# A change to a kernel

A Trainium2 kernel in Tile. Each change is traced through the code before it is run; then its result is given, and at the end why.

## The inputs

From the reference program:

~~~python
D_MODEL = 2048
BATCH = 1
SEQ = 256
DEPTH = 1
N_META = 16
BLOCK_Q = 128
ATT_HEAD_DIM = 64
ATT_V_DIM = 2 * ATT_HEAD_DIM
ATT_WIDTH = D_MODEL // 2
N_ATT_HEADS = ATT_WIDTH // ATT_V_DIM
CONV_WIDTH = D_MODEL // 2
CONV_K = 3
N_BRANCH = 2
QK_WIDTH = N_ATT_HEADS * 2 * ATT_HEAD_DIM
IN_WIDTH = 3 * QK_WIDTH + 3 * CONV_WIDTH
D_FF = ((8 * D_MODEL // 3 + 255) // 256) * 256
RMS_EPS = 1e-6
NEG_INF = -1e30
kernel_name = "hybrid_diffattn_shortconv_macaron"
_drawn_inputs = setup_inputs
def setup_inputs(seed: int = 0) -> dict:
    key = jax.random.key(seed)
    ks = jax.random.split(key, 24)
    D, F = D_MODEL, D_FF
    def nrm(k, shape, scale):
        return jax.random.normal(k, shape, jnp.float32) * scale
    def gain(k, shape):
        return 1.0 + 0.02 * jax.random.normal(k, shape, jnp.float32)
    return {
        "x": nrm(ks[0], (BATCH, SEQ, D), 1.0),
        "meta_tokens": nrm(ks[1], (N_META, D), 1.0),
        "norm_ffn1": gain(ks[2], (DEPTH, D)),
        "ffn1_w_gu": nrm(ks[3], (DEPTH, D, 2 * F), D ** -0.5),
        "ffn1_w_down": nrm(ks[4], (DEPTH, F, D), F ** -0.5),
        "norm_mix": gain(ks[5], (DEPTH, D)),
        "w_in": nrm(ks[6], (DEPTH, D, IN_WIDTH), D ** -0.5),
        "conv_w": nrm(ks[7], (DEPTH, CONV_K, CONV_WIDTH), CONV_K ** -0.5),
        "lambda_q1": nrm(ks[8], (DEPTH, ATT_HEAD_DIM), 0.1),
        "lambda_k1": nrm(ks[9], (DEPTH, ATT_HEAD_DIM), 0.1),
        "lambda_q2": nrm(ks[10], (DEPTH, ATT_HEAD_DIM), 0.1),
        "lambda_k2": nrm(ks[11], (DEPTH, ATT_HEAD_DIM), 0.1),
        "subln": gain(ks[12], (DEPTH, ATT_V_DIM)),
        "w_branch": nrm(ks[13], (DEPTH, N_BRANCH, ATT_WIDTH, D), ATT_WIDTH ** -0.5),
        "w_gate": nrm(ks[14], (DEPTH, D, N_BRANCH * D), D ** -0.5),
        "w_out": nrm(ks[15], (DEPTH, D, D), D ** -0.5),
        "norm_ffn2": gain(ks[16], (DEPTH, D)),
        "ffn2_w_gu": nrm(ks[17], (DEPTH, D, 2 * F), D ** -0.5),
        "ffn2_w_down": nrm(ks[18], (DEPTH, F, D), F ** -0.5),
        "norm_final": gain(ks[19], (D,)),
    }
def setup_inputs(seed=0):
    import zlib
    import numpy as np
    out = dict(_drawn_inputs(seed))
    spreads = {}
    factors = {'norm_ffn1': 5.104,
     'norm_mix': 2.727,
     'lambda_k1': 8.0,
     'lambda_q2': 8.0,
     'subln': 8.0,
     'norm_ffn2': 8.0,
     'norm_final': 2.911}
    for name, (base, spread) in spreads.items():
        noise = np.random.default_rng([zlib.crc32(name.encode()), seed]).standard_normal(out[name].shape)
        drawn = base * np.exp(spread * noise) if base else spread * noise
        out[name] = __import__('jax').numpy.asarray(drawn.astype(out[name].dtype))
    for name, factor in factors.items():
        out[name] = (out[name] * factor).astype(out[name].dtype)
    return out
~~~

## The kernel

This version passes the check below. Parts that the changes do not touch are left out, as marked.

~~~python
import math
from contextlib import ExitStack
import concourse.bass as bass
import concourse.tile as tile
from concourse import mybir
from concourse._compat import with_exitstack
from concourse.masks import make_identity
F32 = mybir.dt.float32
F32R = mybir.dt.float32r
AF = mybir.ActivationFunctionType
ALU = mybir.AluOpType
AX = mybir.AxisListType
P = 128
D = 2048
SEQ = 256
NMETA = 16
T = SEQ + NMETA
F = 5632
DC = D // P
GC = 4
GW = GC * P
W2 = D // 2
NH = 8
HD = 64
EPS = 1e-6
NEG = -1e30
LAM_INIT = 0.8 - 0.6 * math.exp(-0.3 * 0)
KB = 2
W_BUFS = 3
SCRATCH = 4096
N_EV = 8
ST_BUFS = 8
N_ACT = 28
EVICT_AT = 1
WARM = 3
# ... lines 36 to 42 stand in the diff
SHORT = "DDDSDS"
STEP = 6
SQUARES = {2: (0, 1), 4: (2, 3), 6: (4, 5), 8: (6, 7, 8), 10: (9, 10, 11), 12: (12, 13), 14: (14, 15)}
@with_exitstack
def decoder_layer(ctx: ExitStack, tc: tile.TileContext, t, out):
    nc = tc.nc
    const = ctx.enter_context(tc.tile_pool(name="const", bufs=1))
    wpool = ctx.enter_context(tc.tile_pool(name="w", bufs=W_BUFS))
    apool = ctx.enter_context(tc.tile_pool(name="a", bufs=N_ACT))
    tmp = ctx.enter_context(tc.tile_pool(name="tmp", bufs=2))
    spill = ctx.enter_context(tc.tile_pool(name="spill", bufs=1, space=bass.MemoryType.DRAM))
    psum = ctx.enter_context(tc.tile_pool(name="ps", bufs=8, space=bass.MemoryType.PSUM))
    def bank(name):
        return psum.tile([P, 512], F32, tag="acc", name=name)
    def wide(shape, name):
        return tmp.tile(shape, F32, tag="wide", bufs=3, name=name)
    def raw_tile(name):
        return wpool.tile([P, 2, GW], F32, tag="st", bufs=ST_BUFS, name=name)
    def ev(shape, name):
        return tmp.tile(shape, F32, tag="ev", bufs=N_EV, name=name)
    class Chain:
        def __init__(self, engine):
            self.engine, self.last = engine, None
        def __getattr__(self, name):
            f = getattr(self.engine, name)
            def run(*a, **k):
                r = f(*a, **k)
                if self.last is not None:
                    tc.add_manual_dep(
                        r.ins,
                        self.last.name,
                        mybir.DependencyInfo(mybir.DependencyClass.NoSync, mybir.DependencyReason.DATA),
                        reason="chain",
                    )
                self.last = r.ins
                return r
            return run
    sync = Chain(nc.sync)
    ident = const.tile([P, P], F32, name="ident")
    make_identity(nc, ident)
    act1, pe = Chain(nc.scalar), Chain(nc.tensor)
    x = t["x"][0]
    xm = [apool.tile([NMETA, W2], F32, tag="act", name=f"xm{q}") for q in range(2)]
    xin = [[apool.tile([P, W2], F32, tag="act", name=f"xin{q}{i}") for i in range(2)] for q in range(2)]
    grow = const.tile([DC, P], F32, name="grow")
    def load_x(f0, f1):
        q = f0 // W2
        for i in range(2):
            sync.dma_start(out=xin[q][i][:, f0 - q * W2 : f1 - q * W2], in_=x[i * P : (i + 1) * P, f0:f1])
    def load_xm(f0, f1):
        q = f0 // W2
        act1.dma_start(out=xm[q][:, f0 - q * W2 : f1 - q * W2], in_=t["meta_tokens"][:, f0:f1])
    ones = const.tile([P, P], F32, name="ones")
    nc.vector.memset(ones, 1.0)
    idle = wide([P, WARM_COLS], "idle")
    nc.vector.memset(idle, 1.0)
    load_x(0, KB * P)
    load_xm(0, GW)
    act1.dma_start(out=grow, in_=t["norm_ffn1"][0].rearrange("(c p) -> c p", p=P))
    act1.mul(ones[:, 0:1], ones[:, 0:1], 1.0)
    load_xm(GW, W2)
    load_xm(W2, D)
    warm = bank("warm")
    gp = bank("gp")
    def keep_warm(n):
        pe.matmul(warm[:, :n], ident, idle[:, :n], start=True, stop=True)
    for _ in range(WARM):
        keep_warm(WARM_COLS)
    pe.transpose(gp[:, :DC], grow, ident[:DC, :DC])
    NV = 2 * DC + 3 * NH + 1
    vrows = const.tile([NV, P], F32, name="vrows")
    G_MIX, G_FFN2, G_CONV, G_SUB = 0, DC, 2 * DC, NV - 1
    def load_gain(g0, src):
        sync.dma_start(out=vrows[g0 : g0 + DC, :], in_=src.rearrange("(c p) -> c p", p=P))
    lamv = const.tile([P, 4, HD], F32, name="lamv")
    def load_vectors():
        load_gain(G_MIX, t["norm_mix"][0])
        load_gain(G_FFN2, t["norm_ffn2"][0])
        sync.dma_start(
            out=vrows[G_CONV:G_SUB, :], in_=t["conv_w"][0].rearrange("k (c p) -> (k c) p", p=P)
        )
        sync.dma_start(out=vrows[G_SUB:NV, :], in_=t["subln"])
        for i, n in enumerate(("lambda_q1", "lambda_k1", "lambda_q2", "lambda_k2")):
            sync.dma_start(out=lamv[:, i, :], in_=t[n][0:1, :].to_broadcast([P, HD]))
    mask = const.tile([P, T], F32, name="mask")
    nc.vector.memset(mask, 0.0)
    nc.gpsimd.affine_select(
        out=mask[:, T - P :],
        in_=mask[:, T - P :],
        compare_op=ALU.is_ge,
        fill=NEG,
        base=0,
        pattern=[[-1, P]],
        channel_multiplier=1,
    )
    gain1 = const.tile([P, DC], F32, name="gain1")
    nc.vector.tensor_copy(gain1, gp[:, :DC])
    vec = const.tile([P, NV], F32, name="vec")
    def col(i):
        return vec[:, i : i + 1]
    lam = const.tile([P, 1], F32, name="lam")
    subg = const.tile([P, 1], F32, name="subg")
    def make_vec():
        vp = bank("vp")
        nc.tensor.transpose(vp[:, :NV], vrows, ident[:NV, :NV])
        nc.vector.tensor_copy(vec, vp[:, :NV])
    def make_lam():
        lprod = tmp.tile([P, 2, HD], F32, tag="lprod", bufs=1, name="lprod")
        nc.vector.tensor_mul(lprod, lamv[:, 0:4:2, :], lamv[:, 1:4:2, :])
        ldot = const.tile([P, 2], F32, name="ldot")
        nc.vector.tensor_reduce(out=ldot, in_=lprod, axis=AX.X, op=ALU.add)
        lexp = const.tile([P, 2], F32, name="lexp")
        nc.scalar.activation(lexp, ldot, AF.Exp)
        nc.vector.tensor_sub(lam, lexp[:, 0:1], lexp[:, 1:2])
        nc.vector.tensor_scalar_add(lam, lam, LAM_INIT)
        nc.vector.tensor_scalar_mul(subg, col(G_SUB), 1.0 - LAM_INIT)
    sF = [apool.tile([P, GC, T], F32, tag="act", name=f"s{g}") for g in range(DC // GC)]
    def s(c, t0, t1=T):
        return sF[c // GC][:, c % GC, t0:t1]
    class Act:
        def __init__(self, name, chunks, width):
            self.width = width
            self.tiles = [
                apool.tile([P, 2, 2, width], F32R, tag="act", name=f"{name}{g}") for g in range(chunks // 2)
            ]
        def both(self, c, t0, t1):
            return self.tiles[c // 2][:, c % 2, :, t0:t1]
        def part(self, c, lo, t0, t1):
            return self.tiles[c // 2][:, c % 2, lo, t0:t1]
    def split(act, g, src):
        for k in range(2):
            tl, f = act.tiles[2 * g + k], src[:, 2 * k : 2 * k + 2, :]
            nc.scalar.copy(out=tl[:, :, 0, :], in_=f)
            nc.vector.tensor_sub(tl[:, :, 1, :], f, tl[:, :, 0, :].bitcast(F32))
    def gain_split(h, c, gain, act=nc.scalar, dve=nc.vector):
        w = h.width
        hi, lo = h.part(c, 0, 0, w), h.part(c, 1, 0, w)
        act.mul(hi, s(c, T - w), gain)
        dve.scalar_tensor_tensor(
            out=lo, in0=s(c, T - w), scalar=gain, in1=hi.bitcast(F32), op0=ALU.mult, op1=ALU.subtract
        )
    class Norm:
        def __init__(self, n0, name):
            self.n0, self.name, self.ssq, self.act, self.dve = n0, name, None, nc.scalar, nc.vector
        def add(self, c):
            first = self.ssq is None
            if first:
                self.ssq = tmp.tile([P, T], F32, tag="ssq", name="ssq")
            sq = self.ssq if first else tmp.tile([P, T], F32, tag="sq", name="sq")
            self.act.activation(sq[:, self.n0 :], s(c, self.n0), AF.Square)
            if not first:
                self.last = self.dve.tensor_add(self.ssq[:, self.n0 :], self.ssq[:, self.n0 :], sq[:, self.n0 :])
        def end(self):
            n0 = self.n0
            ps = bank("ssq_ps")
            nc.tensor.matmul(ps[:, n0:T], ones, self.ssq[:, n0:], start=True, stop=True)
            ms = tmp.tile([P, T], F32, tag="ms", bufs=1, name="ms")
            nc.vector.tensor_scalar(ms[:, n0:], ps[:, n0:T], 1.0 / D, EPS, op0=ALU.mult, op1=ALU.add)
            self.rstd = tmp.tile([P, T], F32, tag="rstd", name="rstd")
            rsqrt(self.rstd[:, n0:], ms[:, n0:], [P, T - n0], self.name)
        def end_tok(self):
            ms = const.tile([P, 2], F32, name="tms" + self.name)
            for i in range(2):
                ps = bank("ssq_ps")
                nc.tensor.matmul(
                    ps[:, :1], self.ssq[:, NMETA + i * P : NMETA + (i + 1) * P], ones[:, 0:1], start=True, stop=True
                )
                nc.vector.tensor_scalar(ms[:, i : i + 1], ps[:, :1], 1.0 / D, EPS, op0=ALU.mult, op1=ALU.add)
            self.rtok = const.tile([P, 2], F32, name="rtok" + self.name)
            rsqrt(self.rtok, ms, [P, 2], "t" + self.name)
    def rsqrt(out_, ms, shape, name):
        a = tmp.tile([P, T], F32, tag="rsa", bufs=1, name="rsa" + name)[:, : shape[1]]
        nc.scalar.activation(a, ms, AF.Sqrt)
        nc.vector.reciprocal(out_, a)
        nc.vector.tensor_mul(a, out_, out_)
        nc.vector.tensor_mul(a, a, ms)
        nc.vector.tensor_scalar(a, a, -0.5, 1.5, op0=ALU.mult, op1=ALU.add)
        nc.vector.tensor_mul(out_, out_, a)
    class Store:
        def __init__(self):
            self.units, self.kept, self.count, self.v = [], {}, -DC // KB, None
        def want(self, w, r0, c0, c1):
            key = (w.tensor.name, r0, c0)
            self.kept[key] = [spill.tile([P, 2 * GW], F32, name=f"sums{len(self.kept)}{n}") for n in "ab"]
            self.units.append((w, r0, c0, c1, self.kept[key]))
        def get(self, w, r0, c0):
            return self.kept.get((w.tensor.name, r0, c0))
        def tick(self):
            n = self.count % STEP
            self.count += 1
            if self.count <= 0:
                return
            if n == 0 and self.units:
                w, r0, c0, c1, _ = self.units[0]
                self.v = [raw_tile(n) for n in ("ur", "un")]
                for tl, cq in zip(self.v, (c0, c1)):
                    nc.sync.dma_start(
                        out=tl, in_=w[r0 : r0 + 2 * P, cq : cq + GW].rearrange("(c p) f -> p c f", p=P)
                    )
            if n == STEP // 2 and self.v:
                kept = self.units.pop(0)[-1]
                (r, x), self.v = self.v, None
                ta, tb = raw_tile("ua"), raw_tile("ub")
                added(nc.vector, r, x, ta, tb)
                for tl, to in zip((ta, tb), kept):
                    nc.gpsimd.dma_start(out=to, in_=tl.rearrange("p c f -> p (c f)"))
    def added(v, r, x, ta, tb):
        v.tensor_add(ta[:, 0, :], r[:, 0, :], x[:, 0, :])
        v.tensor_add(ta[:, 1, :], x[:, 1, :], x[:, 0, :])
        v.tensor_add(tb[:, 0, :], ta[:, 0, :], x[:, 1, :])
        v.tensor_add(tb[:, 1, :], tb[:, 0, :], r[:, 1, :])
    store = Store()
    pending = []
    side = []
    def linear(act, chunks, w, k0, c0, t0, t1, name, evict, before=None, side_at=(5, 9, 13), evict_at=EVICT_AT):
        n = t1 - t0
        kb = KB
        acc = [bank(f"{name}_{j}") for j in range(GC)]
        for b in range(0, len(chunks), kb):
            blk = chunks[b : b + kb]
            r0 = (k0 + blk[0]) * P
            wh = wpool.tile([P, kb, GW], F32R, tag="wh", name="wh")
            wl = wpool.tile([P, kb, GW], F32R, tag="wl", name="wl")
            m = len(blk)
            sw = raw_tile("st")[:, :m, :]
            src = w[r0 : r0 + m * P, c0 : c0 + GW].rearrange("(c p) f -> p c f", p=P)
            if before is not None:
                before.block(blk, src, sw, wh, wl)
            else:
                nc.sync.dma_start(out=sw, in_=src)
                nc.scalar.copy(out=wh[:, :m, :], in_=sw)
                nc.vector.tensor_sub(wl[:, :m, :], sw, wh[:, :m, :].bitcast(F32))
                store.tick()
            for i, c in enumerate(blk):
                first, last = b + i == 0, b + i == len(chunks) - 1
                for j in range(GC):
                    a, f = acc[j][:, :n], slice(j * P, (j + 1) * P)
                    if 2 * n <= 512:
                        nc.tensor.matmul(acc[j][:, : 2 * n], wh[:, i, f], act.both(c, t0, t1), start=first, stop=False)
                        continue
                    nc.tensor.matmul(a, wh[:, i, f], act.part(c, 0, t0, t1), start=first, stop=False)
                    nc.tensor.matmul(a, wh[:, i, f], act.part(c, 1, t0, t1), start=False, stop=False)
                    nc.tensor.matmul(a, wl[:, i, f], act.part(c, 0, t0, t1), start=False, stop=last)
                if 2 * n <= 512 and i == len(blk) - 1:
                    for k, ck in enumerate(blk):
                        for j in range(GC):
                            nc.tensor.matmul(
                                acc[j][:, :n], wl[:, k, j * P : (j + 1) * P], act.part(ck, 0, t0, t1),
                                start=False, stop=last and k == i,
                            )
                if before is not None and b + i == 0:
                    before.between()
# ... lines 295 to 300 left out
    def total(ps, n):
        if 2 * n > 512:
            return ps[:, :n]
        b = ev([P, SEQ], "half")
# ... lines 305 to 312 left out
    def gate_up(h, half, w_gu, norm, n0, before=None):
        n = T - n0
        m = Act("m", len(half) * GC, n)
        for gi, g in enumerate(half):
            sg = wide([P, GC, T], "sg")
            def gate(pg, sg=sg):
                rstd = norm.rstd[:, n0:]
                for j in range(GC):
                    gs = ev([P, 2, T], "gs")
# ... lines 322 to 330 left out
            linear(h, list(range(DC)), w_gu, 0, g * GW, 0, n, "pg", gate, before=before)
            before = None
            linear(h, list(range(DC)), w_gu, 0, F + g * GW, 0, n, "pu", up)
# ... lines 334 to 349 left out
    class Pairs:
        def __init__(self, name, kinds):
            self.kinds, self.tiles, self.f = kinds, [], {}
            for g, kind in enumerate(kinds):
                if kind == "D":
# ... lines 355 to 359 left out
        def part(self, c, lo, i):
            g, k = c // 2, c % 2
            if self.kinds[g] == "S":
# ... lines 363 to 374 left out
        def gained(self, c, gain):
            g, k = c // 2, c % 2
            if self.kinds[g] == "D":
# ... lines 378 to 391 left out
        def turned(self, g, mt, k):
            pt = bank("mt_ps")
            mixed = self.kinds[g] == "S"
# ... lines 395 to 409 left out
        def __init__(self, prep, products, room, after=()):
# ... lines 411 to 414 left out
        wh = wpool.tile([P, 2, GW], F32R, tag="wh", name="wh")
        wl = wpool.tile([P, 2, GW], F32R, tag="wl", name="wl")
        return wh, wl
    def cast(wt, sw):
        nc.scalar.copy(out=wt[0][:, : sw.shape[1], :], in_=sw)
    def rest(wt, sw):
        m = sw.shape[1]
        dve.tensor_sub(wt[1][:, :m, :], sw, wt[0][:, :m, :].bitcast(F32))
    class Mixed:
        def __init__(self, act, pairs, w, k0, c0, c1, name, evict, steps=(), hold=0):
            self.act, self.w, self.k0, self.c0, self.c1, self.name = act, w, k0, c0, c1, name
            self.kinds = ["D" if hold else act.kinds[g] for g in pairs]
            self.banks, self.count = {}, {}
            for kind in self.kinds:
                for n in ("C11", "C12", "C21") + (("D22",) if kind == "D" else ("P1", "P5", "P6", "P7")):
                    self.count[n] = self.count.get(n, 0) + (6 if kind == "D" else 3)
            self.whole = dict(self.count)
            self.slots = []
            for n, g in enumerate(pairs):
                if self.kinds[n] == "D":
                    self.direct(g, n >= len(pairs) - hold)
                else:
                    self.mixed(g, n > 0 and self.kinds[n - 1] == "D")
# ... lines 438 to 444 left out
            if "S" not in self.kinds:
# ... lines 446 to 453 left out
        def load(self, g, k):
            st = raw_tile("st")
            rows, c0, c1 = self.rows(g, k, 1), self.c0, self.c1
            if c1 == c0 + GW:
                nc.sync.dma_start(out=st.rearrange("p q f -> p (q f)"), in_=rows[:, 0, c0 : c0 + 2 * GW])
            else:
                for q, cq in enumerate((c0, c1)):
                    nc.sync.dma_start(out=st[:, q, :], in_=rows[:, 0, cq : cq + GW])
            return st
        def product(self, n, lhs, wh, wl, f0=0, f1=GW):
# ... lines 464 to 495 left out
        def mixed(self, g, after_direct):
# ... lines 497 to 499 left out
            kept = store.get(self.w, (self.k0 + 2 * g) * P, self.c0)
            def load():
                r, x = v["sr"], v["sx"] = raw_tile("sr"), raw_tile("sx")
                nc.sync.dma_start(out=r, in_=self.rows(g)[:, :, self.c0 : self.c0 + GW])
                if kept is None:
                    nc.sync.dma_start(out=x, in_=self.rows(g)[:, :, self.c1 : self.c1 + GW])
            def adds():
                r, x = v["sr"], v["sx"]
                ta = v["ta"] = raw_tile("ta")
                if kept is None:
# ... lines 510 to 513 left out
            def adds2():
                r, x, ta = v["sr"], v["sx"], v["ta"]
                tb = v["tb"] = raw_tile("tb")
                if kept is None:
# ... lines 518 to 522 left out
            early = kept is None and after_direct
# ... lines 524 to 573 left out
        slots = [x for l in linears for x in l.slots]
        for n in range(ahead):
            slots[n].prep()
        for n, slot in enumerate(slots):
# ... lines 578 to 590 left out
    class Plain:
        def __init__(self, act, w, c0, name, evict, steps=()):
            self.acc, self.slots = [], []
            st = {}
            def prep(b):
                sw = raw_tile("st")
                nc.sync.dma_start(
                    out=sw, in_=w[b * P : (b + 2) * P, c0 : c0 + GW].rearrange("(c p) f -> p c f", p=P)
# ... lines 599 to 602 left out
            def products(b):
# ... lines 604 to 611 left out
                for i, j, f in blocks:
                    nc.tensor.matmul(
                        self.acc[j][:, :SEQ], wl[:, i, f], act.part(b + i, 0, 0, SEQ),
                        start=False, stop=b + i == DC - 1,
                    )
            for b in range(0, DC, 2):
# ... lines 618 to 622 left out
    class Evict:
        def copies(self, B):
            self.q1, self.q5 = ev([P, GW], "q1"), ev([P, GW], "q5")
            nc.scalar.copy(out=self.q1, in_=B["P1"])
            nc.scalar.copy(out=self.q5, in_=B["P5"])
    class Parts:
        def __init__(self, act, off, kinds, name=""):
            self.act, self.off, self.kinds, self.f = act, off, kinds, {}
            self.tiles = {
                g: apool.tile([P, 2, 4, P], F32R, tag="act", name=f"{name}{g}")
                for g, kind in enumerate(kinds)
                if kind == "S"
# ... lines 635 to 641 left out
        def gained(self, c, gain):
            g, k = c // 2, c % 2
            if self.kinds[g] == "D":
# ... lines 645 to 652 left out
    class Gates(Evict):
        def __init__(self, to):
            self.to = to
        def soon(self, B):
            self.q5d, self.w = ev([P, GW], "q5d"), ev([P, GW], "w")
            dve.tensor_add(self.q5d, B["D22"], self.q5)
            dve.tensor_sub(self.w, B["P6"], self.q1)
        def late(self, B):
            q1, q5, q5d, w, to = self.q1, self.q5, self.q5d, self.w, self.to
            to.make()
            w2 = ev([P, GW], "w2")
# ... lines 664 to 683 left out
    class Branch:
        def __init__(self, gates, onto):
            self.gates, self.onto = gates, onto
        def late(self, B):
# ... lines 688 to 693 left out
            if self.onto is not None:
# ... lines 695 to 698 left out
    class Gated(Evict):
        def __init__(self, gi, norm, mt):
            self.gi, self.norm, self.mt = gi, norm, mt
        def soon(self, B):
            self.q5d, self.w = ev([P, GW], "q5d"), ev([P, GW], "w")
            dve.tensor_add(self.q5d, B["D22"], self.q5)
            dve.tensor_sub(self.w, B["P6"], self.q1)
        def late(self, B):
# ... lines 707 to 709 left out
            w2, g0, g1, u0 = [ev([P, GW], n) for n in ("w2", "g0", "g1", "u0")]
# ... lines 711 to 725 left out
    class Added(Evict):
# ... lines 727 to 731 left out
        def soon(self, B):
            self.w = ev([P, GW], "w")
            self.plus(1, 1, B["D22"])
            dve.tensor_sub(self.w, B["P6"], self.q1)
        def late(self, B):
            q1, q5, w = self.q1, self.q5, self.w
            w2 = ev([P, GW], "w2")
# ... lines 739 to 753 left out
    h1 = Act("h1", DC, T)
    norm1 = Norm(0, "1")
    class First:
        def __init__(self):
            self.act, self.dve = act1, Chain(nc.vector)
            self.pt = {}
            norm1.act, norm1.dve = self.act, self.dve
        def hi(self, c):
            self.act.mul(h1.part(c, 0, 0, T), self.pt[c][:, :T], gain1[:, c : c + 1])
        def lo(self, c):
            self.dve.scalar_tensor_tensor(
                out=h1.part(c, 1, 0, T), in0=self.pt[c][:, :T], scalar=gain1[:, c : c + 1],
                in1=h1.part(c, 0, 0, T).bitcast(F32), op0=ALU.mult, op1=ALU.subtract,
            )
        def kept(self, c):
            if c % 2 == 0:
                self.act.copy(out=s(c, 0), in_=self.pt[c][:, :T])
            else:
                self.dve.tensor_copy(s(c, 0), self.pt[c][:, :T])
        def turned(self, c):
            pt = bank("pt")
            q, cs = c // NH, slice(c % NH * P, (c % NH + 1) * P)
            pe.transpose(pt[:, :NMETA], xm[q][:, cs], ident[:NMETA, :NMETA])
            for i in range(2):
                pe.transpose(pt[:, NMETA + i * P : NMETA + (i + 1) * P], xin[q][i][:, cs], ident)
            self.pt[c] = pt
        def whole(self, cs, squares=()):
            for f in (self.hi, self.lo):
                for c in cs:
                    f(c)
            for c in cs[1:]:
                self.kept(c)
            for c in squares:
                norm1.add(c)
            for c in cs[:1]:
                self.kept(c)
        def begin(self, src, sw, wh, wl):
            for c in range(KB):
                sync.dma_start(out=sw[:, c, :], in_=src[:, c, :])
            load_x(KB * P, GW)
            for c in range(KB):
                self.turned(c)
                if c == 0:
                    keep_warm(P)
                self.hi(c)
                self.act.copy(out=wh[:, c, :], in_=sw[:, c, :])
                self.lo(c)
                self.dve.tensor_sub(wl[:, c, :], sw[:, c, :], wh[:, c, :].bitcast(F32))
            for c in range(KB):
                self.kept(c)
        def between(self):
            for c in (2, 3):
                self.turned(c)
            self.whole((2, 3))
        def block(self, blk, src, sw, wh, wl):
            c = blk[0]
            if c == 0:
                self.begin(src, sw, wh, wl)
                return
            sync.dma_start(out=sw, in_=src)
            if c in (2, 4, 6):
                load_x(c // 2 * GW, (c // 2 + 1) * GW)
            if c == 8:
                load_vectors()
            self.act.copy(out=wh, in_=sw)
            self.dve.tensor_sub(wl, sw, wh.bitcast(F32))
            new = [k for k in (c + 2, c + 3) if k < DC]
            for k in new:
                self.turned(k)
            self.whole(new, SQUARES[c])
            if c < DC - 2:
                return
            end = norm1.end
            pending.append(end)
            side.append(make_vec)
            def lam_step():
                with tc.issue_after(norm1.last.ins):
                    make_lam()
            side.append(lam_step)
    w_gu, w_down = t["ffn2_w_gu"][0], t["ffn2_w_down"][0]
    thirds = [list(range(0, 4)), list(range(4, 8)), list(range(8, ng))]
# ... lines 835 to 840 stand in the diff
            for k in in_store(HALF, range(8)):
                store.want(w_gu, 2 * k * P, g * GW, F + g * GW)
        kinds, order = (TURNED, ORDER) if whole else (SHORT, range(6))
        for u in range(2 if whole else 1):
            for k in in_store(kinds, order):
                store.want(w_down, (third[0] * GC + 2 * k) * P, u * W2, u * W2 + GW)
    before1 = First()
    h2 = Act("h2", DC, T)
    norm2 = Norm(0, "2")
    hg = Parts(h2, NMETA, MIXED, "hg")
    kept_s = [spill.tile([P, GC * T], F32, name=f"kept{g}") for g in range(DC // GC)]
    def after1(c):
        gain_split(h2, c, col(G_MIX + c))
        norm2.add(c)
        hg.gained(c, col(G_MIX + c))
        if c % GC == GC - 1:
            g = c // GC
            nc.gpsimd.dma_start(out=kept_s[g], in_=sF[g].rearrange("p c t -> p (c t)"))
        if c == DC - 1:
            side.append(norm2.end)
            side.append(norm2.end_tok)
    for half in halves:
        m = gate_up(h1, half, t["ffn1_w_gu"][0], norm1, 0, before1 if half is halves[0] else None)
        for c in range(0, DC, GC):
            def down(pd, c=c, final=half is halves[-1]):
                for j in range(GC):
                    nc.vector.scalar_tensor_tensor(
                        out=s(c + j, 0), in0=pd[j][:, :T], scalar=0.5, in1=s(c + j, 0), op0=ALU.mult, op1=ALU.add
                    )
                    if final:
                        after1(c + j)
            linear(m, list(range(len(half) * GC)), t["ffn1_w_down"][0], half[0] * GC, c * P, 0, T, "pd", down)
    w_in, w_gate, w_out = t["w_in"][0], t["w_gate"][0], t["w_out"][0]
    w_br = t["w_branch"][0]
    allk = list(range(DC))
    qT, kT = [None, None], [None, None]
    vA = apool.tile([NMETA, NH, P], F32, tag="act", name="vA")
    vN = [apool.tile([P, 2, GC, P], F32, tag="act", name=f"vN{g}") for g in range(2)]
    oN = [apool.tile([P, 2, GC, P], F32, tag="act", name=f"oN{g}") for g in range(2)]
    osq = const.tile([P, 2, NH], F32, name="osq")
    def qk_evict(dst, g, n0, nm):
        def f(ps):
            tl = apool.tile([P, GC, T - n0], F32, tag="act", name=f"{nm}T{g}")
            for j in range(GC):
                nc.vector.tensor_mul(tl[:, j, :], total(ps[j], T - n0), norm2.rstd[:, n0:])
            dst[g] = tl
        return f
    def v_evict(g):
        def f(ps):
            vt = wide([P, GC, T], "vt")
            for j in range(GC):
                nc.vector.tensor_mul(vt[:, j, :], ps[j][:, :T], norm2.rstd)
            steps = []
            def meta():
                pa = bank("pa")
                for j in range(GC):
                    nc.tensor.transpose(pa[:NMETA, j * P : (j + 1) * P], vt[:, j, :NMETA], ident)
                nc.vector.tensor_copy(vA[:, g * GC : (g + 1) * GC, :].rearrange("p c v -> p (c v)"), pa[:NMETA, :])
            def real(i):
                pv = bank("pv")
                for j in range(GC):
                    nc.tensor.transpose(pv[:, j * P : (j + 1) * P], vt[:, j, NMETA + i * P : NMETA + (i + 1) * P], ident)
                nc.scalar.copy(out=vN[g][:, i, :, :].rearrange("p c v -> p (c v)"), in_=pv)
            def all_():
                meta()
                real(0)
                real(1)
            side.insert(0, all_)
        return f
    class Unit:
        def __init__(self, h, qt):
            self.h, self.qt, self.g, self.j = h, qt, h // GC, h % GC
        def scores(self):
            qt, g, j = self.qt, self.g, self.j
            nk = NMETA + (qt + 1) * P
            sc = ev([P, 2, T], "sc")
            for c in range(2):
                rows = slice(c * HD, (c + 1) * HD)
                ps = bank("sc_ps")
                nc.tensor.matmul(
                    ps[:, :nk], qT[g][rows, j, qt * P : (qt + 1) * P], kT[g][rows, j, :nk], start=True, stop=True
                )
                nc.vector.scalar_tensor_tensor(
                    out=sc[:, c, :nk], in0=ps[:, :nk], scalar=HD**-0.5, in1=mask[:, T - nk :], op0=ALU.mult, op1=ALU.add
                )
            mx = tmp.tile([P, 2], F32, tag="mx", name="mx")
            nc.vector.tensor_reduce(out=mx, in_=sc[:, :, :nk], axis=AX.X, op=ALU.max, negate=True)
            sm = tmp.tile([P, 2], F32, tag="sm", name="sm")
            for c in range(2):
                nc.scalar.activation(
                    sc[:, c, :nk], sc[:, c, :nk], AF.Exp, bias=mx[:, c : c + 1], accum_out=sm[:, c : c + 1]
                )
            rs = tmp.tile([P, 2], F32, tag="rs", name="rs")
            nc.vector.reciprocal(rs, sm)
            nc.vector.tensor_mul(rs[:, 1:2], rs[:, 1:2], lam)
            nc.vector.tensor_scalar_mul(sc[:, 1, :nk], sc[:, 1, :nk], rs[:, 1:2])
            nc.vector.scalar_tensor_tensor(
                out=sc[:, 0, :nk], in0=sc[:, 0, :nk], scalar=rs[:, 0:1], in1=sc[:, 1, :nk], op0=ALU.mult, op1=ALU.subtract
            )
            self.sc = sc
        def turn(self):
            qt, sc = self.qt, self.sc
            pa = bank("aT")
            nc.tensor.transpose(pa[:NMETA, 2 * P : 3 * P], sc[:, 0, :NMETA], ident)
            for i in range(qt + 1):
                nc.tensor.transpose(pa[:, i * P : (i + 1) * P], sc[:, 0, NMETA + i * P : NMETA + (i + 1) * P], ident)
            ab = ev([P, 3, P], "ab")
            self.aA, self.aB = ab[:NMETA, 2, :], ab[:, :2, :]
            nc.scalar.copy(out=self.aA, in_=pa[:NMETA, 2 * P : 3 * P])
            nc.scalar.copy(
                out=self.aB[:, : qt + 1, :].rearrange("p i k -> p (i k)"), in_=pa[:, : (qt + 1) * P]
            )
        def values(self):
            h, qt, g, j = self.h, self.qt, self.g, self.j
            po = bank("po")
            nc.tensor.matmul(po[:, :P], self.aA, vA[:, h, :], start=True, stop=False)
            for i in range(qt + 1):
                nc.tensor.matmul(po[:, :P], self.aB[:, i, :], vN[g][:, i, j, :], start=False, stop=i == qt)
            nc.vector.tensor_copy(oN[g][:, qt, j, :], po[:, :P])
            junk = tmp.tile([P, P], F32, tag="junk", bufs=1, name="junk")
            nc.scalar.activation(junk, oN[g][:, qt, j, :], AF.Square, accum_out=osq[:, qt, h : h + 1])
    ya = Act("ya", NH, SEQ)
    ors = const.tile([P, 2 * NH], F32, name="ors")
    def att_norm():
        oms = const.tile([P, 2 * NH], F32, name="oms")
        nc.vector.tensor_scalar(
            oms, osq.rearrange("p a b -> p (a b)"), 1.0 / P, EPS, op0=ALU.mult, op1=ALU.add
        )
        rsqrt(ors, oms, [P, 2 * NH], "o")
    yf = [None, None]
    def att_out(h):
        def f():
            g, j = h // GC, h % GC
            if j == 0:
                yf[g] = wide([P, GC, SEQ], "yf")
            pt = bank("yt")
            for qt in range(2):
                o = oN[g][:, qt, j, :]
                nc.vector.tensor_scalar_mul(o, o, ors[:, qt * NH + h : qt * NH + h + 1])
                nc.tensor.transpose(pt[:, qt * P : (qt + 1) * P], o, ident)
            nc.vector.tensor_scalar_mul(yf[g][:, j, :], pt[:, :SEQ], subg)
            if j == GC - 1:
                split(ya, g, yf[g])
        return f
    for g in range(2):
        linear(h2, allk, w_in, 0, W2 + g * GW, 0, T, "k", qk_evict(kT, g, 0, "k"))
        linear(h2, allk, w_in, 0, g * GW, NMETA, T, "q", qk_evict(qT, g, NMETA, "q"))
        linear(h2, allk, w_in, 0, 2 * W2 + g * GW, 0, T, "v", v_evict(g))
        if g == 0:
            units = [Unit(h, qt) for h in range(NH) for qt in range(2)]
            def att_step(i):
                def f():
                    if 0 <= i - 2 < len(units):
                        units[i - 2].values()
                    if 0 <= i - 1 < len(units):
                        units[i - 1].turn()
                    if i < len(units):
                        units[i].scores()
                return f
            side.extend(att_step(i) for i in range(len(units) + 2))
            side.append(att_norm)
            side.extend(att_out(h) for h in range(NH))
    n0 = NMETA - 2
    nu = T - n0
    yc = Act("yc", NH, SEQ)
    for g in range(2):
        cg = wide([P, GC, T], "cg")
        yv = apool.tile([P, GC, SEQ], F32, tag="act", name=f"yv{g}")
        def c_evict(ps, cg=cg):
            for j in range(GC):
                nc.vector.tensor_mul(cg[:, j, :nu], ps[j][:, :nu], norm2.rstd[:, n0:])
                nc.vector.tensor_mul(cg[:, j, :nu], cg[:, j, :nu], norm2.rstd[:, n0:])
        def u_evict(ps, cg=cg, yv=yv, g=g):
            for j in range(GC):
                nc.vector.tensor_mul(cg[:, j, :nu], ps[j][:, :nu], cg[:, j, :nu])
                taps = [col(G_CONV + k * NH + g * GC + j) for k in range(3)]
                nc.vector.tensor_scalar_mul(yv[:, j, :], cg[:, j, 0:SEQ], taps[0])
                for k in (1, 2):
                    nc.vector.scalar_tensor_tensor(
                        out=yv[:, j, :], in0=cg[:, j, k : k + SEQ], scalar=taps[k], in1=yv[:, j, :],
                        op0=ALU.mult, op1=ALU.add,
                    )
        def b_evict(ps, yv=yv, g=g):
            for j in range(GC):
                nc.vector.tensor_mul(yv[:, j, :], yv[:, j, :], norm2.rstd[:, NMETA:])
                nc.vector.tensor_mul(yv[:, j, :], total(ps[j], SEQ), yv[:, j, :])
            split(yc, g, yv)
        linear(h2, allk, w_in, 0, 4 * W2 + g * GW, n0, T, "c", c_evict)
        linear(h2, allk, w_in, 0, 5 * W2 + g * GW, n0, T, "u", u_evict)
        linear(h2, allk, w_in, 0, 3 * W2 + g * GW, NMETA, T, "b", b_evict)
    def side_step():
        if side:
            side.pop(0)()
    linears = []
    mg = Act("mg", DC, SEQ)
    def mg_back(g, v, k):
        pt = bank("mg_ps")
        q = k // 2
        for c in range(2):
            for i in range(2):
                nc.tensor.transpose(
                    pt[:, (2 * c + i) * P : (2 * c + i + 1) * P],
                    v.tiles[q][:, i, (2 * (k % 2) + c) * P : (2 * (k % 2) + c + 1) * P],
                    ident,
                )
        tl, f = mg.tiles[g], pt.rearrange("p (c t) -> p c t", c=2)
        nc.scalar.copy(out=tl[:, :, 0, :], in_=f)
        todo.insert(0, lambda: dve.tensor_sub(tl[:, :, 1, :], f, tl[:, :, 0, :].bitcast(F32)))
    def fetch_s():
        for g in range(DC // GC):
            sF[g] = apool.tile([P, GC, T], F32, tag="act", name=f"sb{g}")
            nc.gpsimd.dma_start(out=sF[g].rearrange("p c t -> p (c t)"), in_=kept_s[g])
    backs = []
    for dd in range(2):
        d0 = dd * W2
        g1, g0 = Values(True), Values(False)
        steps = list(zip((4, 4, 5, 5), backs))
        if dd == 0:
            steps = [(at, side_step) for at in (1, 1, 2, 2, 3, 3, 4, 4, 5, 5)]
        linears.append(Mixed(hg, range(DC // 2), w_gate, 0, D + d0, D + d0 + GW, "g", Gates(g1), steps))
        linears.append(
            Mixed(Parts(yc, 0, "DDDD"), range(4), w_br[1], 0, d0, d0 + GW, "z", Branch(g1, None))
        )
        linears.append(Mixed(hg, range(DC // 2), w_gate, 0, d0, d0 + GW, "g", Gates(g0)))
        linears.append(
            Mixed(
                Parts(ya, 0, "DDDD"), range(4), w_br[0], 0, d0, d0 + GW, "z", Branch(g0, g1),
                [(0, fetch_s)] if dd else (),
            )
        )
        backs = [lambda v=g1, k=k, dd=dd: mg_back(4 * dd + k, v, k) for k in range(4)]
    h3 = Pairs("h3", HALF)
    norm3 = Norm(NMETA, "3")
    sT = [[apool.tile([P, W2], F32, tag="act", name=f"sT{i}{q}") for q in range(2)] for i in range(2)]
    def turn(d, i):
        pt = bank("st_ps")
        for j in range(GC):
            nc.tensor.transpose(pt[:, j * P : (j + 1) * P], s(d * GC + j, NMETA + i * P, NMETA + (i + 1) * P), ident)
        nc.scalar.copy(out=sT[i][d // 2][:, d % 2 * GW : (d % 2 + 1) * GW], in_=pt)
    for d in range(D // GW):
        def o_evict(ps, d=d):
            for j in range(GC):
                c = d * GC + j
                for k in range(2):
                    nc.vector.tensor_add(s(c, NMETA), ps[j][:, k * SEQ : (k + 1) * SEQ], s(c, NMETA))
                h3.gained(c, col(G_FFN2 + c))
                norm3.add(c)
            if d == D // GW - 1:
                side.insert(0, norm3.end_tok)
            side.extend(lambda d=d, i=i: turn(d, i) for i in range(2))
        steps = [(at, side_step) for at in (3, 5, 6)]
        if d == 0:
            steps = [(0, drain), (1, backs[0]), (1, backs[1]), (1, drain), (2, backs[2]), (2, backs[3]), (2, drain)]
        linears.append(Plain(mg, w_out, d * GW, "o", o_evict, steps))
    gfin = [apool.tile([P, W2], F32, tag="act", name=f"gfin{q}") for q in range(2)]
    fss = const.tile([P, 2, 2 * 2], F32, name="fss")
    pre = const.tile([P, 2], F32, name="pre")
    froot = const.tile([P, 1], F32, name="froot")
    def begin(i):
        ssq = const.tile([P, 1], F32, name=f"fssq{i}")
        dve.tensor_reduce(out=ssq, in_=fss[:, i, :3], axis=AX.X, op=ALU.add)
        dve.tensor_scalar(pre[:, i : i + 1], ssq, 1.0 / D, EPS, op0=ALU.mult, op1=ALU.add)
    def root(i):
        fms, fr, a = [const.tile([P, 1], F32, name=f"{n}{i}") for n in ("fms", "fr", "fa")]
        dve.tensor_scalar(fms, fss[:, i, 3:4], 1.0 / D, pre[:, i : i + 1], op0=ALU.mult, op1=ALU.add)
        nc.scalar.activation(a, fms, AF.Sqrt)
        dve.reciprocal(fr, a)
        dve.scalar_tensor_tensor(out=a, in0=fr, scalar=fr, in1=fms, op0=ALU.mult, op1=ALU.mult)
        dve.tensor_scalar(a, a, -0.5, 1.5, op0=ALU.mult, op1=ALU.add)
        dve.tensor_mul(fr, fr, a)
        return fr
    def finish(i, parts, fr, act_parts):
        for k in (3, 0, 2, 1):
            y = parts[k]
# ... lines 1115 to 1123 left out
    def load_gfin():
        for q in range(2):
            nc.gpsimd.dma_start(
                out=gfin[q],
                in_=t["norm_final"][q * W2 : (q + 1) * W2].rearrange("(o d) -> o d", o=1).to_broadcast([P, W2]),
            )
    for third in thirds:
        kinds, order = (TURNED, ORDER) if len(third) == GC else (SHORT, range(6))
        m = Pairs("m", kinds)
        for gi, g in enumerate(third):
            mt = {}
            steps = list(zip(LATER_AT, turns))
            if third is thirds[0] and gi == 0:
                steps += [(at, side_step) for at in range(2, 14)]
            linears.append(
                Mixed(h3, range(DC // 2), w_gu, 0, g * GW, F + g * GW, "pg", Gated(gi, norm3, mt), steps)
            )
            turns = [lambda m=m, gi=gi, mt=mt, k=k: m.turned(2 * gi + k, mt["mt"], k) for k in range(2)]
        final = third is thirds[-1]
        for u in range(2):
            def after(i, q, u=u, final=final):
# ... lines 1145 to 1152 left out
                y = ev([P, GW], "y") if u else v
# ... lines 1154 to 1185 left out
            linears.append(
                Mixed(
                    m, order, w_down, third[0] * GC, u * W2, u * W2 + GW, "pd",
# ... lines 1189 to 1193 left out
_INS = [
    "x", "meta_tokens", "norm_ffn1", "ffn1_w_gu", "ffn1_w_down", "norm_mix", "w_in", "conv_w", "lambda_q1",
    "lambda_k1", "lambda_q2", "lambda_k2", "subln", "w_branch", "w_gate", "w_out", "norm_ffn2", "ffn2_w_gu",
    "ffn2_w_down", "norm_final",
]
def kernel(**inputs):
# ... lines 1200 to 1204 left out
    for name in _INS:
        a = _np.ascontiguousarray(inputs[name])
        arrays[f"in_{name}_dram"] = a
        args[name] = nc.dram_tensor(f"in_{name}_dram", a.shape, mybir.dt.from_np(a.dtype), kind="ExternalInput").ap()
    out = nc.dram_tensor("out_dram", (1, SEQ, D), F32, kind="ExternalOutput").ap()
# ... lines 1210 to 1213 left out
~~~

## The check

Each version is built for the chip and then run in the instruction-level simulator with its race detector on. The run must end, and the outputs must be finite and agree with the reference within bounds. A version can fail by a data race, a semaphore race, a deadlock, NaN or inf, wrong values, a read of memory that it has not written, or a refusal by the build. The simulator fills memory that was never written with NaN and refuses most reads of bytes that still belong to an earlier tile. Tile gives a tile its slot at its first write; tiles of one tag take their slots in the order in which the code first writes them, while other ready work may be reordered; a deadlock over slots is found when the kernel is built.

## Change 1, to the kernel above

~~~diff
--- before.py
+++ after.py
@@ -36,7 +36,7 @@
 WARM_COLS = 256
 HOLD = 3
 LATER_AT = (4, 5)
-MIXED = "DDDSDSDS"
+MIXED = "DSDSDSDS"
 HALF = "DDDDSSSS"
 TURNED = "DSDSDSDS"
 ORDER = (0, 2, 4, 6, 1, 3, 5, 7)
@@ -835,6 +835,8 @@
     def in_store(kinds, order):
         at = [g for g in order if kinds[g] == "S"]
         return [g for n, g in enumerate(at) if n or len(at) < 4]
+    for c0 in range(0, 2 * D, W2):
+        store.want(t["w_gate"][0], 2 * MIXED.index("S") * P, c0, c0 + GW)
     for third in thirds:
         whole = len(third) == GC
         for g in third:
~~~

### Trace

1. Hunk 1 changes `MIXED` from "DDDSDSDS" to "DSDSDSDS". Group 1 (chunks 2, 3) becomes S in `hg = Parts(h2, NMETA, MIXED, "hg")` and in the four gate `Mixed` linears. It touches one more "act" tile of `[P, 2, 4, P]` and the order in which "acc" banks are opened. Hunk 2 adds four `store.want` calls on `w_gate`, hence eight DRAM tiles and four more units at the front of `store.units`.

2. Do the new keys match the reader? `MIXED.index("S")` is 1, so r0 = 256, and c0 runs over 0, 1024, 2048, 3072. The reader asks for `(self.k0 + 2 * g) * P` = 256 with g = 1, k0 = 0. Its c0 values are `D + d0` = 2048, 3072 and `d0` = 0, 1024, each with c1 = c0 + GW. All four match. Names `sums{len(self.kept)}` are evaluated before insertion, so they stay unique.

3. Are all units written before use? Old units: 11 groups times 3 is 33; w_down gives 2 thirds times 2 times 3, which is 12, plus 2 for SHORT. That is 47, now 51. Ticks: 21 gate_up linears of 8 blocks (168), down blocks 88, w_in linears 12 times 8 (96), together 352. `count` starts at -8, so active values are 0..343. Finishes at 3, 9, ..., 339 number 57. Unit 51 finishes at 303, and the `w_gate` units finish first, at 3, 9, 15 and 21. Each reader comes later in the program, and the kept tiles are tracked by Tile, so no unwritten DRAM is read.

4. Does the fourth hg tile overfill the 28 "act" slots? In the last FFN1 down: sF 4, h2 8, hg 4, plus m with two tiles per group of the half. A half of 6 groups gives 12, total 28; 5 groups gives 26. The definition of `halves` is not printed. In attention: h2 8, hg 4, q/k 4, vA 1, vN 2, oN 2 is 21, plus yv and yc within 28. In the gate linears an S group uses its hg tile beside its h2 tile, so h2 and hg together hold 12. A tile here is at most 4352 bytes, and the slot size is unchanged.

5. Which banks does a gate linear hold? The counts name C11, C12, C21 and D22 for D, and C11, C12, C21, P1, P5, P6, P7 for S. With both kinds that makes eight names. `Evict.copies` copies `B["P1"]` into `[P, GW]`, 512 fp32, a full 2 KiB bank. The Trainium skill's PSUM page gives 8 banks per partition, and `psum` has `bufs=8` on tag "acc". From the time all names are open, no bank is free until some count is complete.

6. When are they open? `self.load(g, k)` fetches one row chunk of a D pair, which points to two slots per D pair. Old order: pairs 0, 1, 2 are D, so slots 0..5 use only four banks. New order: pair 0 takes slots 0 and 1, and S pair 1 starts at slot 2, opening the P banks. The last S pair is 7, so the P counts (3 per S pair) complete only at the end of the linear.

7. Who asks for another bank meanwhile? For dd = 1, `steps = list(zip((4, 4, 5, 5), backs))` runs `mg_back`, which does `bank("mg_ps")` and four PE transposes per call. For dd = 0, side steps at 1..5 may call `att_out`, which takes `bank("yt")`. By count about two `att_out` calls remain, plausibly spent at slot 1. The `mg_back` calls are certain.

8. Trip at slots 4 and 5, dd = 1: formerly these were chunks of D pair 2, with four banks open and four spare. Now they follow the start of S pair 1 at slot 2. With the eight names open, the first write of `mg_ps` needs a ninth bank. The banks held are released only after later matmuls of pairs 2..7, whose writes stand after it in tag order. That closes a cycle. The bodies of `mixed` and the slot loop are left out, so it is not shown how many slots pair 1 spans or when each P bank is first written; a long spread could leave one free.

9. Is the kept-after-D form itself new? `early = kept is None and after_direct` is false here. The SHORT w_down already has S at pair 3 after D with a kept unit, so the branch is exercised. Bank counts are rebuilt from `kinds`, with 4 D and 4 S, so start and stop follow.

10. Weighing: the store keys, its capacity and the visible act-slot counts close. The open fault is bank exhaustion in the dd = 1 gate linear, where `mg_back` at slots 4 and 5 falls among S products. The forecast is a deadlock over "acc" slots found at build, with the unseen slot layout as the doubt.

Verdict before the run: it deadlocks (chance of passing: 27 in 100).

### Result

The version deadlocked.

~~~text
DeadlockException: Deadlock detected!
Tile mg_ps_14229 (needed by I-14230, InstMatmult from kernel.py::1043) is waiting for a slot of tag 'acc' of pool 'ps' (bufs=8); all of that tag's slots are held by gC11_14150, gC12_14154, gC21_14158, gD22_14162, gP1_14190, gP5_14201, gP6_14222, gP7_14205.
Tile wh_14323 (needed by I-14325, InstTensorCopy from kernel.py::419) is waiting for a slot of tag 'wh' (without tag= or offset=, a tile's tag is its name) of pool 'w' (bufs=3); all of that tag's slots are held by wh_14269, wh_14286, wh_14311.
If the tiles on a line above must be live at the same time, raise bufs= for their tag or give some of them another tag.
  line 1212, in kernel: with tile.TileContext(nc) as tc:
~~~

## Trying a fix

Steps 5 to 8 found this fault. `mg_ps_14229`, wanted by matmult I-14230 at kernel.py::1043, is the ninth "acc" bank of step 8; `gC11_14150` to `gP7_14205` are the eight open names of step 5. The `wh_14323` line, for I-14325 with `bufs=3`, is likely the queue behind it. The repair must finish `mg_back` within pair 0.

~~~diff
--- before.py
+++ after.py
@@ -1057,5 +1057,5 @@
         d0 = dd * W2
         g1, g0 = Values(True), Values(False)
-        steps = list(zip((4, 4, 5, 5), backs))
+        steps = [(0, drain)] + [(1, f) for b in (backs[:2], backs[2:]) for f in (*b, drain)]
         if dd == 0:
             steps = [(at, side_step) for at in (1, 1, 2, 2, 3, 3, 4, 4, 5, 5)]
~~~

All four `mg_ps` tiles are now written, and their deferred `tensor_sub` readers drained, while likely only C11, C12, C21 and D22 are open. Two extra banks at a time make six of eight, and `MIXED` and the stored sums stay. The `w_out` steps already use `drain` at slot 0 after the same kind of linear. The new risk is the unseen eviction timing: values of the preceding branch must be complete by slot 1. That precedent makes passing likely. Chance of passing: 77 in 100.

The patched version passed the check.

The pass confirms that `mg_back` gets its banks when it runs at slot 1; the patched version was not run on a chip. The patch cures the fault and keeps the change, but gives up the spread of these steps over slots 4 and 5. Where a D pair's slots lie, and what `drain` does, rested on left-out lines. "The repair must finish `mg_back` within pair 0" is too strict: `Mixed` takes its pair order as an argument, though no reordering was run.

## Why change 1 failed

The rule is the pool's: `psum` has `bufs=8` for tag "acc", so a tile of that tag waits until one of eight is released. By the `Mixed` counts each P bank needs 3 products from each of four S pairs, the last from pair 7, which stands after the transposes. Before the change, "DDDSDSDS" put three D pairs first, which use only C11, C12, C21 and D22 and left four slots free while the `backs` ran.

On a chip. The build stops while the instructions are being ordered, so no program exists and nothing reaches a chip.

The trace in hindsight. Steps 5 to 8 decided it: eight bank names, a pool of eight, and `mg_back` at slots 4 and 5 asking for a ninth. One reason in step 8 does not follow. Tiles of one tag take their slots in the order of their first writes, so tag order does not hold back later products into banks that are already open. What kept those products behind the transposes rests on left-out lines; the message shows only that the weight tiles `wh` had stalled as well. The store figures of step 3 also hold on a recount: 47 plus 4 is 51 units, 352 ticks, 57 finishing chances, the 51st at 303.

Step 6 rested on left-out lines for the slots per D pair, and step 8 said so of the span of pair 1 and the first writes of the P banks. The first run settles that doubt: all four P banks were held when `mg_ps` was wanted. Step 7's count of remaining `att_out` calls was an estimate, and the message names `mg_ps`, not `yt`. Step 4's attention sum left out the tiles of `ya`; the patched version, which keeps the fourth `hg` tile, passed, so the "act" slots suffice.

To carry over. When a change moves the point at which a linear opens its PSUM accumulators, count the open banks at each slot where an attached step takes a bank of the same tag. Here the S kind names seven banks and the D kind adds `D22`; opening all eight ahead of those steps leaves them no slot unless one can be released first.
